# A change to a kernel

A Trainium2 kernel in raw Bass. Each change is traced through the code before it is run; then its result is given, and at the end why.

## The inputs

From the reference program:

~~~python
D_MODEL = 2048
BATCH = 1
SEQ = 256
DEPTH = 1
MLA_HEADS = 8
MLA_Q_RANK = 512
MLA_KV_RANK = 256
MLA_NOPE_DIM = 128
MLA_ROPE_DIM = 64
MLA_QK_DIM = MLA_NOPE_DIM + MLA_ROPE_DIM
MLA_V_DIM = 128
MLA_WIDTH = MLA_HEADS * MLA_V_DIM
ROPE_THETA = 10000.0
Q_BLOCK = 128
NEG_INF = -1e30
GLA_HEADS = 4
GLA_VALUE_DIM = D_MODEL // 2
GLA_KEY_DIM = GLA_VALUE_DIM // 2
GLA_HEAD_K = GLA_KEY_DIM // GLA_HEADS
GLA_HEAD_V = GLA_VALUE_DIM // GLA_HEADS
GLA_GATE_RANK = 16
GLA_GATE_TAU = 16.0
GLA_CHUNK = 64
MIX_WIDTH = MLA_WIDTH + GLA_VALUE_DIM
IN_SPLITS = (MLA_Q_RANK, MLA_KV_RANK, MLA_ROPE_DIM,
             GLA_KEY_DIM, GLA_KEY_DIM, GLA_VALUE_DIM, GLA_GATE_RANK, GLA_VALUE_DIM)
IN_COLS = sum(IN_SPLITS)
D_FF = -(-8 * D_MODEL // (3 * 256)) * 256
N_MOD = 6
RMS_EPS = 1e-6
N_MEM = 256
NSA_HEADS = 16
NSA_GROUPS = 4
NSA_HPG = NSA_HEADS // NSA_GROUPS
HEAD_DIM = 64
NSA_WIDTH = NSA_HEADS * HEAD_DIM
KV_WIDTH = NSA_GROUPS * HEAD_DIM
CMP_LEN = 32
CMP_STRIDE = 16
def setup_inputs(seed=0):
    out = dict(first_inputs(seed))
    for name, value in second_inputs(seed + 1).items():
        if name != "x":
            out[name + "_2"] = value
    return out
def setup_inputs(seed=0):
    import zlib
    import numpy as np
    out = dict(_drawn_inputs(seed))
    spreads = {}
    factors = {'g_pre_mix': 2.747,
     'g_post_mix': 4.431,
     'g_q': 8.0,
     'g_kv': 7.691,
     'g_gla': 15.135,
     'g_pre_ffn': 4.171,
     'g_post_ffn': 18.768,
     'rel_bias_2': 2.868,
     'ln_mix_pre_2': 4.563,
     'ln_mix_post_2': 4.875,
     'ln_x_pre_2': 5.249,
     'ln_x_post_2': 14.878,
     'ln_mem_2': 3.442,
     'ln_ffn_pre_2': 3.566,
     'ln_ffn_post_2': 17.056,
     'cmp_pe_2': 24.174,
     'pool_scale_2': 5.413}
    for name, (base, spread) in spreads.items():
        noise = np.random.default_rng([zlib.crc32(name.encode()), seed]).standard_normal(out[name].shape)
        drawn = base * np.exp(spread * noise) if base else spread * noise
        out[name] = __import__('jax').numpy.asarray(drawn.astype(out[name].dtype))
    for name, factor in factors.items():
        out[name] = (out[name] * factor).astype(out[name].dtype)
    return out
~~~

## The kernel

This version passes the check below. Parts that the changes do not touch are left out, as marked.

~~~python
from contextlib import ExitStack, contextmanager
import numpy as np
import concourse.bass as bass
from concourse import mybir
F32 = mybir.dt.float32
F32R = mybir.dt.float32r
I32 = mybir.dt.int32
U32 = mybir.dt.uint32
ACT = mybir.ActivationFunctionType
ALU = mybir.AluOpType
AX = mybir.AxisListType
P = 128
SEQ, D, RB = 256, 2048, 2
KT = D // P
EPS = 1e-6
NEG = -1e30
MH, QR, KVR, NOPE, ROPE, VD = 8, 512, 256, 128, 64, 128
# ... lines 18 to 22 left out
Z_CQ, Z_CKV, Z_KR = 0, QR, QR + KVR
Z_QG = Z_KR + ROPE
Z_KG = Z_QG + GKEY
# ... lines 26 to 29 left out
ZCH = [(Z_VG + 640, 400), (Z_QG, GKEY), (Z_KG, GKEY), (Z_VG, 320), (Z_VG + 320, 320), (0, 416), (416, 416), (Z_RG, 512), (Z_RG + 512, 512)]
ZN = len(ZCH)
NH, NG, HD = 16, 4, 64
HPG = NH // NG
KVW = NG * HD
CL, CS, CHID = 32, 16, 128
NCMP = (SEQ - CL) // CS + 1
NCMP0 = (P - CL) // CS + 1
POOLW = (2, 4, 8, 16)
PG, PGW = 4, 256
# ... lines 40 to 43 left out
Z2W = Z2_M + 2 * D
Z2N = 8
Z2_PARTS = [(0, Z2_M // Z2N), (Z2_M, 2 * D // Z2N)]
# ... lines 47 to 53 left out
def unit(u):
    i, par, r = u // 4, (u % 4) // 2, u % 2
    return 8 * (i // 4) + 4 * par + i % 4, i, par, r
# ... lines 57 to 99 left out
class Slabs:
    def __init__(self):
        self.raw = self.lin = 0
# ... lines 103 to 105 left out
    def loop(self, i, count, praw, plin, i0=0):
        assert praw % 4 == 0 and plin % 2 == 0
        r, n = self.raw, self.lin
        self.i, self.i0, self.praw, self.plin = i, i0, praw, plin
        yield
        assert self.raw == r + praw and self.lin == n + plin, (self.raw - r, self.lin - n)
        self.i = None
        self.praw = self.plin = 0
        self.raw += praw * (count - 1)
# ... lines 115 to 117 left out
    def raws(self, ahead=0):
        return self.plus(self.raw + ahead, self.praw)
    def lins(self, ahead=0):
        return self.plus(self.lin + ahead, self.plin)
    def landed(self):
        return self.plus(16 * (self.raw // 4 + 1), 4 * self.praw)
    def next(self, linear=True):
        self.raw += 1
        self.lin += linear
# ... lines 127 to 152 left out
def build(nc, A, out):
    ctx = ExitStack()
    with ctx:
        named = {}
        def S(name):
            if name not in named:
                named[name] = ctx.enter_context(nc.semaphore(name))
            return named[name]
# ... lines 161 to 167 left out
        raw = sb("raw", [P, 4, 2048])
        wh = sb("wh", [P, 2, 2048], F32R)
        wl = sb("wl", [P, 2, 2048], F32R)
        X = sb("X", [P, RB, D])
# ... lines 172 to 187 left out
        cT = sb("cT", [P, KT])
# ... lines 189 to 201 left out
        ROWB = at("ROWB", [P, RB, D], zb)
        MEM = at("MEM", [P, RB, D], xt0)
# ... lines 204 to 206 left out
        JUNK = at("JUNK", [P, D], zb + 4 * 8192)
# ... lines 208 to 210 left out
        ACC = at("ACC", [P, D], zb + 4 * 13408)
# ... lines 212 to 215 left out
        G = at("G", [P, D], misc)
        XN = at("XN", [P, RB, D], xt1)
# ... lines 218 to 282 left out
        assert base[0] <= nc.sbuf_usable_end, (base[0], nc.sbuf_usable_end)
        def NSPROB(k):
            return Z2[:, k, Z2_KV:Z2_KV + 512] if k < 2 else nprob[:, k - 2, :]
        def QT(i, par, r):
            c0 = 256 * (i % 4) + P * r
            return Z2[HD * par:HD * par + HD, i // 4, c0:c0 + P]
        def KT2(g, n):
            return Z2[HD * (g % 2):HD * (g % 2) + HD, g // 2, Z2_KV + 512:Z2_KV + 1536].rearrange("p (b c) -> p b c", b=2)[:, :, 0:n]
        def band(g):
            return Z2[:, g // 2, 3 * P * (g % 2):3 * P * (g % 2) + 3 * P]
        def TMPP(g):
            return Z2[:, g % 2, Z2_KV:Z2_KV + 512]
        xqT = at("xqT", [P, XH, SEQ], xt0)
        xp = at("xp", [P, 2, 512], xt0 + 4 * 1024)
        xpT = at("xpT", [P, 2, 512], xt0 + 4 * 2048)
        rel_d = nc.dram_tensor("rel_scratch", [NH, P, REL_W], F32, kind="Internal").ap()
        def kview(w, rows):
            return w.rearrange("(t p) n -> p t n", p=P)
        W = {k: kview(A[k], None) for k in (
            "w_ada", "w_in", "w_uq", "w_uk", "w_uv", "w_out", "w_ffn_gate", "w_ffn_up", "w_ffn_down", "w_in_2",
            "w_br_attn_2", "w_br_pool_2", "w_mix_out_2", "w_xq_2", "w_xkv_2", "w_xo_2", "w_gate_2", "w_up_2",
            "w_down_2")}
        wpool = A["w_pool_2"].rearrange("g (t p) n -> p g t n", p=P)
        block = ctx.enter_context(nc.Block())
        slab_done, hi_made, slab_used, chunk_out = S("slab_done"), S("hi_made"), S("slab_used"), S("chunk_out")
        landed = [S(f"slab_landed{k}") for k in range(4)]
        @block.sync
        def _(sp):
            st = Slabs()
            def slab(src, parts, linear=True):
                r = st.raw
                if r >= 4:
                    sp.wait_ge(slab_done, st.raws(-3))
                n = int(np.prod(parts))
                dst = raw[:, r % 4, 0:n]
                if len(parts) == 2:
                    dst = dst.rearrange("p (t n) -> p t n", t=parts[0])
                if len(parts) == 3:
                    dst = dst.rearrange("p (g t n) -> p g t n", g=parts[0], t=parts[1])
                sp.dma_start(dst, src).then_inc(landed[r % 4], 16)
                st.next(linear)
            def ada(v, k):
                slab(W["w_ada"][:, k, v * D:(v + 1) * D], (D,), False)
            def cols(w, s, c0, width):
                slab(W[w][:, 4 * s:4 * s + 4, c0:c0 + width], (4, width))
            def load(name, dst, src, **how):
                sp.dma_start(dst, src, **how).then_inc(S(name), 16)
            load("con_in", CON[:, :], A["const"])
            load("pos_in", posi[:, :], A["positions"].rearrange("(r p) -> p r", p=P), allow_slow_non_contiguous=True)
            load("mem_in", MEM[:, :, :], A["mem_2"].rearrange("(r p) n -> p r n", p=P))
            at_row = 0
            for name, n in (("g_pre_mix", 16), ("g_pre_ffn", 16), ("ln_mix_pre_2", 16), ("ln_x_pre_2", 16),
                            ("ln_mem_2", 16), ("ln_ffn_pre_2", 16), ("c", 16), ("g_q", 4), ("g_kv", 2),
                            ("pool_scale_2", 8)):
                load("vec_in", VROW[at_row:at_row + n, :], A[name].rearrange("(t p) -> t p", p=P))
                at_row += n
            load("vec_in", BROW[0:96, :], A["b_ada"].rearrange("(t p) -> t p", p=P))
            load("vec_in", BROW[96:112, :], A["g_post_mix"].rearrange("(t p) -> t p", p=P))
            load("vec_in", BROW[112:128, :], A["g_post_ffn"].rearrange("(t p) -> t p", p=P))
# ... lines 342 to 356 stand in the diff
                for c in range(ZK):
# ... lines 358 to 369 stand in the diff
                    load("gla_in", wgu[0:GR, :], A["w_gate_up"])
                    load("gla_in", wgu[GR:GR + 1, :], A["b_gate"].rearrange("(a n) -> a n", a=1))
                    load("gla_in", ggla[:, :], A["g_gla"].partition_broadcast(P))
            for n in range(ZR):
                cols("w_in", n % 4, *ZCH[ZK + n // 4])
                if n in ADA_SHIFT:
                    ada(2, ADA_SHIFT.index(n))
                if n in ADA_NEXT:
                    ada(3, ADA_NEXT.index(n))
            for c in range(3):
                cols("w_uq", 0, 512 * c, 512)
                ada(3, 4 + c)
            slab(W["w_uk"], (2, 1024))
            ada(3, 7)
            slab(W["w_uv"], (2, 1024))
            for k in range(8, KT):
                ada(3, k)
            for c in range(4):
                for s in range(4):
                    cols("w_out", s, 512 * c, 512)
                    ada(4, 4 * c + s)
            def ffn(gate, up, down, extra):
                def ada_row(q):
                    if extra and st.i is not None and st.praw == 16:
                        slab(W["w_ada"][:, bass.ds(st.i * 4 + q, 1), 5 * D:6 * D], (1, D), False)
                def part(w, j):
                    for s in range(4):
                        src = bass.ds(j * 512, 512) if st.i is not None else slice(j * 512, j * 512 + 512)
                        slab(W[w][:, 4 * s:4 * s + 4, src], (4, 512))
                def part_down(j):
                    for n in range(4):
                        src = bass.ds(j * 4, 4) if st.i is not None else slice(j * 4, j * 4 + 4)
                        slab(W[down][:, src, 512 * n:512 * n + 512], (4, 512))
                        if n % 2:
                            ada_row(2 + n // 2)
                part(gate, 0)
                part(up, 0)
                for first, last, per in ((0, FN_ADA, 16), (FN_ADA, FN - 1, 12)) if extra else ((0, FN - 1, 12),):
                    with sp.Fori(first, last) as i, st.loop(i, last - first, per, 12, first):
                        part(gate, i + 1)
                        ada_row(0)
                        part(up, i + 1)
                        ada_row(1)
                        part_down(i)
                part_down(FN - 1)
            ffn("w_ffn_gate", "w_ffn_up", "w_ffn_down", True)
            def z2_cols(first, count, c0, width):
                with sp.Fori(first, first + count) as i, st.loop(i, count, 8, 8, first):
                    for c in range(2):
                        for s in range(4):
                            slab(W["w_in_2"][:, 4 * s:4 * s + 4, bass.ds(i * (2 * width) + (c0 + c * width), width)], (4, width))
            z2_cols(0, 2, *Z2_PARTS[0])
            sp.wait_ge(S("x_added"), added("y1"))
            for k in range(2):
                load("cmp_in", w2s[:, k, :], A["cmp_w2_2"][k])
                load("cmp_in", perow[CS * k:CS * k + CS, :].rearrange("l (h d) -> l h d", h=2),
                     A["cmp_pe_2"][k].rearrange("(h l) d -> l h d", h=2))
            for k in range(2):
# ... lines 428 to 430 left out
            sp.wait_ge(S("rel_out"), 16)
# ... lines 432 to 434 left out
            slab(wpool, (4, 2, 256))
            cols("w_br_attn_2", 0, 0, 512)
            sp.wait_ge(S("n_scored"), UNITS)
# ... lines 438 to 444 left out
            sp.wait_ge(S("turned"), TURN0["att"] + TURN_N["att"])
# ... lines 446 to 451 left out
            sp.wait_ge(S("x_added"), added("mix"))
# ... lines 453 to 456 left out
            sp.wait_ge(S("x_added"), added("xo"))
            load("gain_in", G[:, :], A["ln_ffn_post_2"].partition_broadcast(P))
            rows = out.rearrange("(r p) n -> p r n", p=P)
            for c in range(4):
                sp.wait_ge(S("x_added"), added("y2", c))
                load("stored", rows[:, :, 512 * c:512 * c + 512], X[:, :, 512 * c:512 * c + 512])
            sp.wait_ge(S("stored"), 16 * 4)
        @block.scalar
        def _(act):
# ... lines 466 to 468 left out
            def hi(width=2048):
                act.wait_ge(landed[st.raw % 4], st.landed())
                if st.lin >= 2:
                    act.wait_ge(slab_used, st.lins(-1))
                act.activation(wh[:, st.lin % 2, 0:width], raw[:, st.raw % 4, 0:width], ACT.Copy).then_inc(hi_made, 1)
                st.next()
            def skip(n=1):
                for _ in range(n):
                    st.next(False)
# ... lines 478 to 494 left out
            def post_root(name):
                j = NORMS.index(name)
                act.wait_ge(S("squared"), RB * j + RB)
                f(nstat[:, j, 1, :], nstat[:, j, 0, :], ACT.Sqrt, "rooted", scale=1.0 / D, bias=eps[:, 0:1])
# ... lines 499 to 530 left out
            f(cT[:, :], vT[:, V_C:V_C + 16], ACT.Silu, "c_gated")
# ... lines 532 to 535 left out
            norm_stats("x", lambda r: X[:, r, :], D)
# ... lines 537 to 543 left out
            norm_stats("mem", lambda r: MEM[:, r, :], D)
# ... lines 545 to 554 left out
            def z_evac(c, done):
                c0, width = ZCH[c]
                act.wait_ge(slab_used, done)
                for r in range(RB):
                    act.activation(Z[:, r, c0:c0 + width], PB[z_banks(c)[r]][:, 0:width], ACT.Silu if c0 >= Z_RG else ACT.Copy)\
# ... lines 560 to 622 left out
            def latent(name):
                c0, n = {"cq": (Z_CQ, QR), "ckv": (Z_CKV, KVR)}[name]
                return lambda r: Z[:, r, c0:c0 + n]
# ... lines 626 to 684 left out
            for h in range(MH + 2):
# ... lines 686 to 692 left out
                if 0 <= g < MH:
                    act.wait_ge(S("maxed"), RB * (g + 1))
                    for r in range(RB):
                        part = prob[:, g % 2, P * r:P * (2 * r + 1)]
                        f(part, part, ACT.Exp, "exped", bias=mst[:, g % 4, 0, r:r + 1], accum_out=mst[:, g % 4, 1, r:r + 1])
# ... lines 698 to 726 left out
            def ffn(k, pre, after, more, gain=None):
                if k == 0:
                    norm_stats(pre, lambda r: X[:, r, :], D, after)
                    norm_rows(pre, lambda r: X[:, r, :], lambda r: ROWB[:, r, :])
                turn_hi(pre, XTh, gain=gain, between=hi)
                if k:
                    norm_stats(pre, lambda r: X[:, r, :], D, after)
# ... lines 734 to 777 left out
            norm_stats("z2", lambda r: X[:, r, :], D, "y1")
# ... lines 779 to 791 left out
            def z2_evac(n):
                part, k = n // Z2N, n % Z2N
                c0, width = Z2_PARTS[part]
                for r in range(RB):
                    act.wait_ge(S("first_row"), n - 3) if r == 0 else act.wait_ge(slab_used, first + 4 * (n - 3))
                    act.activation(Z2[:, r, c0 + width * k:c0 + width * k + width], PB[r][:, 0:width], ACT.Copy,
# ... lines 798 to 815 left out
            def merge_gate(c0, n):
                act.wait_ge(chunk_out, RB * (CHUNK0["zin2"] + Z2N + (c0 + n) // 512))
                for r in range(RB):
                    part = Z2[:, r, Z2_M + c0:Z2_M + c0 + n]
                    f(part, part, ACT.Sigmoid, "merge_gated")
            for m in range(STEPS):
# ... lines 822 to 837 left out
                if m == STEP_K:
                    act.wait_ge(S("nk_turned"), 2)
                    for p in range(2):
                        for b in range(2):
                            c0 = Z2_KV + 512 * (1 + b)
                            f(Z2[:, p, c0:c0 + SEQ], PB[4 + p][:, SEQ * b:SEQ * b + SEQ], ACT.Copy, "nk_out")
                    for r in range(RB):
                        f(Z2[:, r, Z2_GL:Z2_U], Z2[:, r, Z2_GL:Z2_U], ACT.Sigmoid, "gates_out")
                if m == STEP_CS[-1]:
                    for r in range(RB):
                        act.wait_ge(S("c_shifted"), r + 1)
                        part = pcs[:, r, :, 0:(NCMP0, NCMP)[r]]
                        f(part, part, ACT.Exp, "c_exped")
# ... lines 851 to 882 left out
            norm_stats("xq", lambda r: X[:, r, :], D, "mix")
# ... lines 884 to 914 left out
        def _(pe):
            st = Slabs()
            def turn(name, src, ready, groups=None, after=None):
                ready()
                for b in groups or range(TURN_N[name]):
# ... lines 920 to 922 left out
                    elif g >= 2:
# ... lines 924 to 940 left out
            def slab_mm(banks, kts, width, first, last, lhs=None, half=False, row_free=None):
                hi_t, lo_t = lhs or (XTh, XTl)
                pe.wait_ge(slab_done, st.raws(1))
# ... lines 944 to 948 left out
                    for q, k in enumerate(kts):
                        rows = slice(P * r, P * r + P)
                        out_ = PB[banks[r]][:, 0:width]
                        pe.matmul(out_, hi_t[:, k, rows], w[0][:, q, :], start=first and q == 0, stop=False)
                        pe.matmul(out_, hi_t[:, k, rows], w[1][:, q, :], start=False, stop=False)
                        mm = pe.matmul(out_, lo_t[:, k, rows], w[0][:, q, :], start=False, stop=last and q == n - 1)
                    if half and r == 0:
                        mm.then_inc(S("first_row"), 1)
                mm.then_inc(slab_used, 1)
                st.next()
            def chunk(c, kts, width, skip=(0, 0, 0, 0), free=None, turning=None, ready=None):
                if free is not None:
                    pe.wait_ge(chunk_out, free)
                elif c >= 2:
                    pe.wait_ge(chunk_out, RB * (c - 1))
                n = len(kts) // 4
                def part(s):
                    if ready:
                        ready(s)
                    slab_mm((2 * (c % 2), 2 * (c % 2) + 1), kts[4 * s:4 * s + 4], width, s == 0, s == n - 1)
                    for _ in range(skip[s]):
                        st.next(False)
                if turning:
                    turn_into(*turning[:3], part, *turning[3:])
                else:
                    for s in range(n):
                        part(s)
            ALL = list(range(KT))
            def mod_sum(v):
                pe.wait_ge(slab_done, st.raws())
                pe.wait_ge(S("mod_ready"), v + 6)
                for k in range(KT):
                    mm = pe.matmul(PB[7][:, k:k + 1], ACC[:, P * k:P * k + P], ones[:, 0:1], start=True, stop=True)
                mm.then_inc(S("mod_sum"), 1)
            def gain_rows(banks):
                for b in range(4):
                    if b >= len(banks):
                        pe.wait_ge(S("g_out"), gain_rows.n + b - 1)
                    for k in range(4):
                        mm = pe.matmul(PB[banks[b % len(banks)]][:, P * k:P * k + P],
                                       gT[:, 4 * b + k:4 * b + k + 1].broadcast_to([P, P]), ident, start=True, stop=True)
                    mm.then_inc(S("g_wide"), 1)
                gain_rows.n += 4
            gain_rows.n = 0
            pe.wait_ge(S("con_in"), 16)
            pe.wait_ge(S("vec_in"), 16 * 13)
            pe.transpose(PB[0][:, 0:126], VROW[0:126, :], ident[0:126, 0:126]).then_inc(S("vec_turned"), 1)
            pe.transpose(PB[1][:, 0:P], BROW[:, :], ident).then_inc(S("vec_turned"), 1)
            pe.wait_ge(S("rel_bias_in"), 32)
            pe.transpose(PB[2][0:BUCKETS, 0:NH], rb16[:, :], ident[0:NH, 0:NH]).then_inc(S("rel_turned"), 1)
            pe.wait_ge(S("rel_turned_out"), 1)
            pe.matmul(PB[3][0:NH, 0:SEQ], rbT[:, :], onehot[:, :], start=True, stop=True).then_inc(S("rel_made"), 1)
            turn("mem", lambda r, k: MEM[:, r, P * k:P * k + P], lambda: pe.wait_ge(S("mem_in"), 16))
            turned_ready("mem")
            turn("x", lambda r, k: XN[:, r, P * k:P * k + P], lambda: pe.wait_ge(S("normed"), RB))
            def mod_parts(q):
                pe.wait_ge(slab_done, st.raws())
                for v in range(2):
# ... lines 1007 to 1013 stand in the diff
            def xkv(n):
                c, s = XKV[n]
                slab_mm((6, 7), ALL[4 * s:4 * s + 4], 512, s == 0, s == 3, lhs=(MTh, MTl))
            pe.wait_ge(S("rel_row"), 1)
            pe.wait_ge(S("vec_out"), 2)
            for _ in range(4):
                st.next(False)
            turned_ready("x")
            xkv(0)
            for _ in range(4):
                st.next(False)
            for q in range(4):
                mod_parts(q)
                xkv(2 * q + 1)
                pe.wait_ge(S("x_lo"), 2 * q + 2)
                for c in range(ZK):
                    slab_mm(z_banks(c), ALL[4 * q:4 * q + 4], ZCH[c][1], q == 0, q == 3)
                    if q < 3 and c < 2:
                        st.next(False)
                        st.next(False)
                if q == 1:
                    pe.wait_ge(chunk_out, RB)
                    for b in range(2):
                        for k in range(2):
                            for r in range(RB):
                                h = 2 * b + k
                                mm = pe.transpose(PB[6 + b][:, SEQ * k + P * r:SEQ * k + P * r + P],
                                                  TMP[:, r, XD * h:XD * h + XD], ident)
                        mm.then_inc(S("xk_turned"), 1)
                if q < 3:
                    st.next(False)
                    if q == 1:
                        pe.wait_ge(S("xk_out"), 2)
                    xkv(2 * q + 2)
                    for _ in range(3):
                        st.next(False)
            def a_turn():
                pe.wait_ge(chunk_out, RB * 3)
                for r in range(RB):
                    mm = pe.transpose(PB[6][0:GR, P * r:P * r + P], Z[:, r, Z_AG:Z_RG], ident)
                mm.then_inc(S("a_turned"), 1)
            def gate():
                pe.wait_ge(chunk_out, RB * 5)
                pe.wait_ge(S("gla_in"), 48)
                pe.wait_ge(S("a_out"), 2)
                for r in range(RB):
                    pe.matmul(PB[4 + r][:, :], aT[:, P * r:P * r + P], wgu[:, :], start=True, stop=True).then_inc(S("gate_in"), 1)
            def cumulated():
                pe.wait_ge(S("log_a"), RB)
                for bank, within in ((6, tri), (4, rev)):
                    for r in range(RB):
                        pe.matmul(PB[bank + r][:, :], within, la[:, r, :], start=True, stop=True).then_inc(S("cum"), 1)
            def decayed_whole():
                pe.wait_ge(S("edec_out"), RB)
                for h in range(GH):
                    for r in range(RB):
                        n = NCH * h + 2 * r
                        mm = pe.matmul(PB[4][:, n:n + 2], la[:, r, GK * h:GK * h + GK], tri[:, CH - 1:P:CH], start=True, stop=True)
                mm.then_inc(S("cum"), 1)
            def qk_turn():
# ... lines 1074 to 1076 left out
                for b in range(4):
                    c0 = (Z_QG, Z_KG)[b % 2]
                    for k in range(2):
                        for r in range(RB):
                            h = 2 * (b // 2) + k
                            mm = pe.transpose(PB[QK_BANK[b]][:, SEQ * k + P * r:SEQ * k + P * r + P],
                                              Z[:, r, c0 + GK * h:c0 + GK * h + GK], ident)
# ... lines 1084 to 1123 left out
            for n in range(ZR):
# ... lines 1125 to 1128 left out
                if n in ADA_SHIFT or n in ADA_NEXT:
                    st.next(False)
# ... lines 1131 to 1159 left out
            for c in range(3):
                chunk(CHUNK0["uq"] + c, [0, 1, 2, 3], 512)
                st.next(False)
            pe.wait_ge(S("gla_done"), RB * GH)
            pe.wait_ge(slab_done, st.raws(1))
# ... lines 1165 to 1175 left out
            st.next()
            st.next(False)
            pe.wait_ge(slab_done, st.raws(1))
# ... lines 1179 to 1190 left out
            st.next()
            st.next(False)
# ... lines 1193 to 1199 left out
            for t in range(MH + 3):
# ... lines 1201 to 1228 left out
                if t == MH + 1:
                    for _ in range(7):
                        st.next(False)
# ... lines 1232 to 1252 left out
            def ffn(k, pre):
                b0 = RB * FN * k
                y0 = 8 * (FN + 1) * k
                def gate_up(j):
                    for half in range(2):
# ... lines 1258 to 1268 left out
                        if st.praw == 16:
                            st.next(False)
# ... lines 1271 to 1280 left out
                def down(j):
                    pe.wait_ge(S("hid_lo"), j * 2 + (b0 + 2))
                    for n in range(4):
# ... lines 1284 to 1293 left out
                        if st.praw == 16 and n % 2:
                            st.next(False)
# ... lines 1296 to 1323 left out
            def raw_turn(b):
# ... lines 1325 to 1327 left out
                for k in range(2):
                    for r in range(RB):
                        c0 = Z2_KV + KVW * (b // 2) + HD * (2 * (b % 2) + k)
                        cols = slice(SEQ * k + P * r, SEQ * k + P * r + P)
                        pe.transpose(PB[4 + b][0:HD, cols], Z2[:, r, c0:c0 + HD], ident)
                        mm = pe.matmul(PB[4 + b][HD:2 * HD, cols], Z2[:, r, c0:c0 + HD], ident, start=True, stop=True)
# ... lines 1334 to 1341 left out
            def compressed():
                pe.wait_ge(S("gelued"), 2)
                for par in range(2):
                    mm = pe.matmul(PB[6][HD * par:HD * par + HD, 0:NG // 2 * NCMP].rearrange("p (q n) -> p q n", q=NG // 2),
                                   w2s[:, 0, :], hidT[:, 0, :].rearrange("p (q g n) -> p g q n", g=2, n=NCMP)[:, par, :, :],
# ... lines 1347 to 1363 left out
            def key_turn():
                pe.wait_ge(S("nq_out"), 4)
                pe.wait_ge(chunk_out, RB * (CHUNK0["zin2"] + 6))
                for p in range(2):
                    for b in range(2):
                        for r in range(RB):
                            c0 = Z2_KV + 512 * (1 + b) + P * p
                            mm = pe.transpose(PB[4 + p][:, SEQ * b + P * r:SEQ * b + P * r + P], Z2[:, r, c0:c0 + P], ident)
                    mm.then_inc(S("nk_turned"), 1)
            def scores(u):
                h, i, par, r = unit(u)
# ... lines 1375 to 1379 left out
                pe.matmul(PB[2 + u % 2][:, 0:2 * nk].rearrange("p (b n) -> p b n", b=2), QT(i, par, r), KT2(g, nk),
                          start=True, stop=True).then_inc(S("n_scored"), 1)
            def cmp_scores(r):
                pe.wait_ge(S("nq_out"), 4)
                n_c = (NCMP0, NCMP)[r]
                for u in range(r, UNITS, RB):
                    h, i, par, _ = unit(u)
                    c0 = 16 * (8 * r + i)
                    mm = pe.matmul(PB[7 - par][:, c0:c0 + n_c], QT(i, par, r), kcT[HD * par:HD * par + HD, h // HPG // 2, 0:n_c],
# ... lines 1389 to 1410 left out
            def weighted(u):
                h, i, par, r = unit(u)
# ... lines 1413 to 1419 left out
                for b in range(2):
                    for k in range(r + 1):
                        c0 = Z2_KV + KVW * (3 + 2 * b) + HD * g
                        blk_ = b * (r + 1) + k
                        pe.matmul(PB[7][:, HD * b:HD * b + HD], pT[:, u % 2, P * blk_:P * blk_ + P],
                                  Z2[:, k, c0:c0 + HD], start=k == 0, stop=k == r)
                pe.matmul(PB[7][:, 2 * HD:3 * HD], pcT[:, 2 * r + h // 8, :], vcb[:, h // 8, h % 8, :], start=True, stop=True)\
                    .then_inc(S("n_pv"), 1)
            def pool_mix(g):
# ... lines 1429 to 1431 left out
                elif g == 2:
# ... lines 1433 to 1435 left out
                for t in range(2):
                    c0 = Z2_U + PGW * g + P * t
                    bank = PB[POOL_BANK[g]]
                    pe.matmul(bank[:, SEQ * t:SEQ * t + SEQ], Z2[:, 0, c0:c0 + P], band(g)[:, 0:SEQ], start=True, stop=False,
                              skip_group_check=True)
                    pe.matmul(bank[:, SEQ * t + P:SEQ * t + SEQ], Z2[:, 1, c0:c0 + P], band(g)[:, SEQ:], start=False,
# ... lines 1442 to 1474 left out
            pe.wait_ge(slab_done, st.raws(1))
# ... lines 1476 to 1485 left out
            st.next()
# ... lines 1487 to 1543 left out
        def _(dve):
# ... lines 1545 to 1548 left out
            def lo(width=2048):
                dve.wait_ge(hi_made, st.lins(1))
                tt(wl[:, st.lin % 2, 0:width], raw[:, st.raw % 4, 0:width], f32(wh[:, st.lin % 2, 0:width]),
                   ALU.subtract).then_inc(slab_done, 1)
                st.next()
            def ada(k, k0=None):
                dve.wait_ge(landed[st.raw % 4], st.landed())
                if st.raw or st.i is not None:
                    dve.wait_ge(slab_done, st.raws())
                w = raw[:, st.raw % 4, :]
                if k0 is not None:
                    ins = dve.scalar_tensor_tensor(ACC[:, :], w, cT[:, bass.ds(k0 + k, 1)], ACC[:, :], ALU.mult, ALU.add)
                elif k == 0:
                    ins = dve.tensor_scalar(ACC[:, :], w, cT[:, 0:1], None, ALU.mult)
                else:
                    ins = dve.scalar_tensor_tensor(ACC[:, :], w, cT[:, k:k + 1], ACC[:, :], ALU.mult, ALU.add)
                ins.then_inc(slab_done, 1)
                st.next(False)
            def mod_fin(v):
# ... lines 1568 to 1571 left out
                elif v == 4:
# ... lines 1573 to 1616 left out
                        if b:
                            rest(b - 1)
                        if between and b in (4, 6, 8):
                            between()
                else:
                    for b in range(n):
                        rest(b) if gain is None else gained_rest(b)
                        if between and b in (3, 5, 7):
                            between()
            def norm_row2(name):
                j = NORMS.index(name)
                norm_inv(name)
                dve.wait_ge(S("rooted_inv"), j + 1)
                dst = XN if name == "x" else ROWB
                dve.tensor_scalar(dst[:, 1, :], X[:, 1, :], nstat[:, j, 2, 1:2], None, ALU.mult).then_inc(S("normed"), 1)
            def weigh(name, c):
                m = 4 * RB * POST.index(name) + RB * c
                for r in range(RB):
                    dve.wait_ge(S("part_sq"), m + r + 1)
                    y = ROWB[:, r, 512 * c:512 * c + 512]
                    tt(y, y, G[:, 512 * c:512 * c + 512], ALU.mult).then_inc(S("weighed"), 1)
            def add_normed(name):
                j, q = NORMS.index(name), POST.index(name)
                dve.wait_ge(S("part_sq"), 4 * RB * (q + 1))
                dve.tensor_reduce(nstat[:, j, 0, :], psq[:, q, :, :], AX.X, ALU.add).then_inc(S("squared"), RB)
                weigh(name, 3)
                norm_inv(name)
                dve.wait_ge(S("rooted_inv"), j + 1)
                dve.wait_ge(S("weighed"), 4 * RB * (q + 1))
                for c in range(4):
                    for r in range(RB):
                        x, y = (t[:, r, 512 * c:512 * c + 512] for t in (X, ROWB))
                        dve.scalar_tensor_tensor(x, y, nstat[:, j, 2, r:r + 1], x, ALU.mult, ALU.add).then_inc(S("x_added"), 1)
            dve.memset(eps[:, :], EPS).then_inc(S("zeroed"), 1)
            dve.memset(one[:, :], 1.0).then_inc(S("zeroed"), 1)
            dve.wait_ge(S("con_in"), 16)
            dve.wait_ge(S("pos_in"), 16)
            link(dve.tensor_copy(posf[:, :], posi[:, :]))
            a, t, m = (ropes[:, k, :, :, :] for k in range(3))
            for r in range(RB):
                for k in range(2):
                    link(dve.tensor_scalar(a[:, r, k, :], invf, posf[:, r:r + 1], None, ALU.mult))
            for k in range(2):
                link(dve.tensor_scalar(t[:, :, k, :], a[:, :, k, :], 1.0 / (2.0 * np.pi), 0.25 if k == 0 else 0.0, ALU.mult, ALU.add))
            link(dve.tensor_scalar(m, t, MAGIC, None, ALU.add))
            link(dve.tensor_scalar(t, m, -MAGIC, None, ALU.add))
            for q, part in enumerate(TWO_PI_PARTS):
                src, dst = ((a, m), (m, a), (a, m))[q]
                link(dve.scalar_tensor_tensor(dst, t, -part, src, ALU.mult, ALU.add))
            link(dve.tensor_scalar(m[:, :, 0, :], m[:, :, 0, :], np.pi / 2, None, ALU.add))
            dve.tensor_scalar(ang[:, :, :, :], m, 3.1415925, -3.1415925, ALU.min, ALU.max).then_inc(S("angle"), 1)
            for k in range(2):
                dve.wait_ge(S("vec_turned"), k + 1)
                n = (126, P)[k]
                dve.tensor_copy((vT, bT)[k][:, 0:n], PB[k][:, 0:n]).then_inc(S("vec_out"), 1)
            dve.wait_ge(S("rel_turned"), 1)
            dve.tensor_copy(rbT[:, :], PB[2][0:BUCKETS, 0:NH]).then_inc(S("rel_turned_out"), 1)
            dve.wait_ge(S("rel_made"), 1)
# ... lines 1675 to 1696 stand in the diff
                        ins.then_inc(slab_done, 1)
                st.next(False)
            ada_part.n = 0
            def mod_part(q):
                cols = slice(4 * q, 4 * q + 4)
                dve.wait_ge(S("mod_sum"), 2 * q + 2)
                tt(modA[:, 0, cols], mod_at(q)[:, 0:4], bT[:, cols], ALU.add).then_inc(S("mod_ready"), 1)
                link(tt(mtmp[:, cols], mod_at(q)[:, 4:8], bT[:, KT + 4 * q:KT + 4 * q + 4], ALU.add))
                dve.scalar_tensor_tensor(modA[:, 1, cols], mtmp[:, cols], 1.0, vT[:, V_PRE_MIX + 4 * q:V_PRE_MIX + 4 * q + 4],
                                         ALU.add, ALU.mult).then_inc(S("mod_ready"), 1)
            def h_gained(q):
                dve.wait_ge(S("turn_free"), TURN0["x"] + TURN_N["x"])
                dve.wait_ge(S("mod_ready"), 2 * q + 2)
                for b in (2 * q, 2 * q + 1):
                    for kt in (2 * b, 2 * b + 1):
                        ins = dve.tensor_scalar(XG[:, kt, :], XS[:, kt, :], modA[:, 1, kt:kt + 1], modA[:, 0, kt:kt + 1],
                                                ALU.mult, ALU.add)
                    ins.then_inc(S("gained"), 1)
            def h_lo(q):
                for b in (2 * q, 2 * q + 1):
                    dve.wait_ge(S("gained"), b + 1)
                    dve.wait_ge(S("turn_hi"), HI0["x"] + b + 1)
                    part = slice(2 * b, 2 * b + 2)
# ... lines 1720 to 1731 stand in the diff
                mod_part(q)
                h_gained(q)
                h_lo(q)
                for c in range(ZK):
# ... lines 1736 to 1747 stand in the diff
                dve.tensor_copy(aT[0:GR, :], PB[6][0:GR, 0:SEQ]).then_inc(S("a_out"), 2)
            def log_a():
                for r in range(RB):
                    dve.wait_ge(S("log1p"), r + 1)
                    dve.scalar_tensor_tensor(la[:, r, :], PB[4 + r][:, :], 0.0, kd[:, r, :], ALU.min, ALU.subtract)\
                        .then_inc(S("log_a"), 1)
            def q_decayed():
                dve.wait_ge(S("einv_out"), RB)
                for r in range(RB):
                    q = Z[:, r, Z_QG:Z_KG]
                    dve.scalar_tensor_tensor(q, q, GK ** -0.5, eb[:, r, :], ALU.mult, ALU.mult).then_inc(S("decayed"), 1)
            def k_decayed():
                for r in range(RB):
                    k = Z[:, r, Z_KG:Z_VG]
                    dve.wait_ge(S("edec_out"), r + 1)
                    tt(kd[:, r, :], k, kd[:, r, :], ALU.mult).then_inc(S("k_decayed"), 1)
                    dve.wait_ge(S("k_decayed"), r + 1)
                    tt(k, k, einv[:, r, :], ALU.mult).then_inc(S("decayed"), 1)
            def masked():
                for b in range(2):
                    dve.wait_ge(S("gla_scored"), b + 1)
                    for k in range(2):
                        for r in range(RB):
                            ins = dve.copy_predicated(attT[:, 2 * b + k, r, :], tri.bitcast(U32),
                                                      PB[6 + b][:, SEQ * k + P * r:SEQ * k + P * r + P])
                    ins.then_inc(S("att_masked"), 1)
            def state_steps(pair):
                dve.wait_ge(S("state_add"), pair + 1)
                for m in range(6 * pair, 6 * pair + 6):
                    h, n = m // 3, m % 3
                    bank, half = state_at(h, n)
                    src = PB[bank][:, GV * half:GV * half + GV]
                    if n == 0:
                        dve.tensor_copy(states[:, h, 0, :], src).then_inc(S("stated"), 1)
                    else:
                        dve.wait_ge(S("stated"), m)
                        dve.scalar_tensor_tensor(states[:, h, n, :], states[:, h, n - 1, :], decay[:, h, n:n + 1], src,
                                                 ALU.mult, ALU.add).then_inc(S("stated"), 1)
            for n in range(ZR):
                lo(4 * ZCH[ZK + n // 4][1])
                if n == 2:
                    a_out()
                if n == 5:
                    log_a()
                if n == 7:
                    q_decayed()
                if n == 8:
                    k_decayed()
                if n == 9:
                    link(dve.memset(attT[:, :, :, :], 0.0))
                if n == 11:
                    masked()
                if n == 13:
                    state_steps(0)
                if n == 15:
                    state_steps(1)
                if n == 20:
                    norm_inv("cq")
# ... lines 1806 to 1875 left out
            def ada_lo():
                ada(next(scale_f))
# ... lines 1878 to 1888 left out
            def ffn(k, pre, gain, shift, more):
# ... lines 1890 to 1930 left out
                if k == 0:
                    link(dve.memset(ACC[:, :], 0.0))
# ... lines 1933 to 1989 left out
            def biased(u):
                h, i, par, r = unit(u)
# ... lines 1992 to 2008 left out
            def cmp_shifted():
# ... lines 2010 to 2012 left out
                for r in range(RB):
                    n = (NCMP0, NCMP)[r]
                    c0 = (P - 1 + CL, CL - 1)[r]
                    part, top = pcs[:, r, :, 0:n], cst[:, 0, r, :]
                    for par in range(2):
                        def heads(ap):
                            return ap.rearrange("p (a q b) c -> p a q b c", q=2, b=4)[:, :, par, :, :]
                        link(tt(heads(part), PB[7 - par][:, P * r:P * r + P].rearrange("p (a b c) -> p a b c", a=2, b=4)[:, :, :, 0:n],
                                heads(REL[:, :, c0:c0 + CS * (n - 1) + 1:CS]), ALU.add))
                    link(dve.tensor_reduce(top, part, AX.X, ALU.max))
                    link(dve.tensor_scalar(top, top, -1e29, None, ALU.max))
                    tt(part, part, top.unsqueeze(2).broadcast_to([P, NH, n]), ALU.subtract).then_inc(S("c_shifted"), 1)
# ... lines 2025 to 2031 left out
            def cmp_weighed():
                dve.wait_ge(S("gates_out"), RB)
                dve.wait_ge(S("c_exped"), RB)
                for r in range(RB):
                    part, den, wt = pcs[:, r, :, 0:(NCMP0, NCMP)[r]], cst[:, 1, r, :], cst[:, 2, r, :]
                    link(dve.tensor_reduce(den, part, AX.X, ALU.add))
# ... lines 2038 to 2040 left out
                    tt(part, part, wt.unsqueeze(2).broadcast_to([P, NH, (NCMP0, NCMP)[r]]), ALU.mult).then_inc(S("c_prob"), 1)
            def gathered(u):
                h, i, par, r = unit(u)
# ... lines 2044 to 2099 left out
            def merge(c):
# ... lines 2101 to 2103 left out
                for r in range(RB):
                    ga, gp = (Z2[:, r, Z2_M + D * k + 512 * c:Z2_M + D * k + 512 * c + 512] for k in range(2))
# ... lines 2106 to 2150 left out
def kernel(**inputs):
# ... lines 2152 to 2156 left out
    drop = ("w_ada", "b_ada", "g_pre_mix", "g_post_mix", "w_in", "g_q", "w_uq", "g_kv", "w_uk", "w_uv", "w_gate_up", "b_gate",
# ... lines 2158 to 2162 left out
    A = {name: nc.dram_tensor(f"in_{name}", a.shape, mybir.dt.from_np(a.dtype), kind="ExternalInput").ap()
         for name, a in host.items()}
    out = nc.dram_tensor("out_x", (SEQ, D), F32, kind="ExternalOutput").ap()
    build(nc, A, out)
    r = run_bass_kernel_spmd(nc, [{f"in_{name}": a for name, a in host.items()}], core_ids=[0])
    return r.results[0]["out_x"].reshape(1, SEQ, D)
~~~

## The check

Each version is built for the chip and then run in the instruction-level simulator with its race detector on. The run must end, and the outputs must be finite and agree with the reference within bounds. A version can fail by a data race, a semaphore race, a deadlock, NaN or inf, wrong values, a read of memory that it has not written, or a refusal by the build. The simulator fills memory that was never written with NaN and refuses most reads of bytes that still belong to an earlier tile. The race detector takes semaphore waits and drains, with what follows from them, as order. Queue order serves between TensorE's matmuls and transposes, except in the row-tile case below; on another engine it does not order a compute instruction's write after an earlier compute instruction's read, whatever the distance. It also counts as data races, when nothing orders them, two engines on one PSUM bank and 32-partition quadrant, reads included; two matmuls from different row tiles of one tiling mode into one bank and quadrant; and two Pool instructions in which different Q7 cores both read or both write the same 16 partitions, the cores being counted from each operand's start partition. A wait on an engine's compute instruction covers its earlier compute instructions. Most reads of SBUF or PSUM bytes last written under another tensor's name are refused, padding included.

## Change 1, to the kernel above

~~~diff
--- before.py
+++ after.py
@@ -342,15 +342,21 @@
             load("rel_bias_in", rb16[:, :], A["rel_bias_2"])
             load("rel_bias_in", onehot[:, :], A["onehot"])
             load("x_in", X[:, :, :], A["x"].rearrange("(r p) n -> p r n", p=P))
-            def ada_part(v, q, s):
-                slab(W["w_ada"][:, 4 * s:4 * s + 4, v * D + 512 * q:v * D + 512 * q + 512], (4, 512), False)
+            def ada_part(q, s):
+                r = st.raw
+                if r >= 4:
+                    sp.wait_ge(slab_done, st.raws(-3))
+                for t in range(2):
+                    both = W["w_ada"][:, 2 * s + t, 0:2 * D].rearrange("p (v n) -> p v n", v=2)[:, :, 512 * q:512 * q + 512]
+                    sp.dma_start(raw[:, r % 4, 1024 * t:1024 * t + 1024].rearrange("p (v n) -> p v n", v=2), both)\
+                        .then_inc(landed[r % 4] if t else S("half_landed"), 16)
+                st.next(False)
             def xkv(n):
                 c, s = XKV[n]
                 cols("w_xkv_2", s, 512 * c, 512)
-            for v in range(2):
-                for s in range(4):
-                    ada_part(v, 0, s)
-                if v == 0:
+            for s in range(8):
+                ada_part(0, s)
+                if s == 3:
                     xkv(0)
             for q in range(4):
                 xkv(2 * q + 1)
@@ -358,12 +364,12 @@
                     cols("w_in", q, *ZCH[c])
                     if q < 3 and c < 2:
                         for s in range(2 * c, 2 * c + 2):
-                            ada_part(0, q + 1, s)
+                            ada_part(q + 1, s)
                 if q < 3:
-                    ada_part(1, q + 1, 0)
+                    ada_part(q + 1, 4)
                     xkv(2 * q + 2)
-                    for s in range(1, 4):
-                        ada_part(1, q + 1, s)
+                    for s in range(5, 8):
+                        ada_part(q + 1, s)
                 if q == 1:
                     sp.wait_ge(S("rel_row"), 1)
                     sp.wait_ge(S("angle"), 1)
@@ -1007,7 +1013,7 @@
                     for k in range(4):
                         o = mod_at(q)[:, 4 * v + k:4 * v + k + 1]
                         for par in range(2):
-                            c0 = 512 * (2 * v + par) + P * k
+                            c0 = 512 * (2 * par + v) + P * k
                             mm = pe.matmul(o, ACC[:, c0:c0 + P], ones[:, 0:1], start=q == 0 and par == 0, stop=par == 1,
                                            skip_group_check=True)
                     mm.then_inc(S("mod_sum"), 1)
@@ -1675,22 +1681,17 @@
             dve.tensor_copy(relrow[:, 0:SEQ], PB[3][0:NH, 0:SEQ]).then_inc(S("rel_row"), 1)
             dve.memset(relrow[:, SEQ:REL_W], NEG).then_inc(S("rel_row"), 1)
             dve.wait_ge(S("c_gated"), 1)
-            def ada_part(v, q, s):
-                dve.wait_ge(landed[st.raw % 4], st.landed())
-                for t in range(4):
-                    part = ACC[:, 512 * (2 * v + t % 2):512 * (2 * v + t % 2) + 512]
-                    w, c = raw[:, st.raw % 4, 512 * t:512 * t + 512], cT[:, 4 * s + t:4 * s + t + 1]
-                    if s == 0 and t < 2:
+            def ada_part(q, s):
+                for t in range(2):
+                    dve.wait_ge(S("half_landed"), 16 * (8 * q + s + 1)) if t == 0 else dve.wait_ge(landed[st.raw % 4], st.landed())
+                    part = ACC[:, 1024 * t:1024 * t + 1024]
+                    w, c = raw[:, st.raw % 4, 1024 * t:1024 * t + 1024], cT[:, 2 * s + t:2 * s + t + 1]
+                    if s == 0:
                         ins = dve.tensor_scalar(part, w, c, None, ALU.mult)
                     else:
-                        if t == 0:
-                            dve.wait_ge(S("ada_step"), ada_part.n)
-                        elif t == 1:
-                            dve.wait_ge(slab_done, st.raws())
-                        else:
-                            dve.wait_ge(S("ada_step"), ada_part.n - 1)
+                        dve.wait_ge(S("ada_step"), ada_part.n) if t == 0 else dve.wait_ge(slab_done, st.raws())
                         ins = dve.scalar_tensor_tensor(part, w, c, part, ALU.mult, ALU.add)
-                    if t < 3:
+                    if t == 0:
                         ins.then_inc(S("ada_step"), 1)
                         ada_part.n += 1
                     else:
@@ -1720,12 +1721,12 @@
                     tt(XTl[:, part, :], XG[:, part, :], f32(XTh[:, part, :]), ALU.subtract).then_inc(S("x_lo"), 1)
             turn_lo("mem", MTh, MTl, gain=vT[:, V_LN_MEM:V_LN_MEM + KT])
             for s in range(4):
-                ada_part(0, 0, s)
+                ada_part(0, s)
                 if s == 1:
                     norm_row2("x")
             lo()
-            for s in range(4):
-                ada_part(1, 0, s)
+            for s in range(4, 8):
+                ada_part(0, s)
             norm_inv("mem")
             for q in range(4):
                 lo()
@@ -1736,12 +1737,12 @@
                     lo(4 * ZCH[c][1])
                     if q < 3 and c < 2:
                         for s in range(2 * c, 2 * c + 2):
-                            ada_part(0, q + 1, s)
+                            ada_part(q + 1, s)
                 if q < 3:
-                    ada_part(1, q + 1, 0)
+                    ada_part(q + 1, 4)
                     lo()
-                    for s in range(1, 4):
-                        ada_part(1, q + 1, s)
+                    for s in range(5, 8):
+                        ada_part(q + 1, s)
             def a_out():
                 link(dve.memset(aT[:, :], 1.0))
                 dve.wait_ge(S("a_turned"), 1)
~~~

### Trace

1. The diff, hunk by hunk.
   - Sync engine: `ada_part(v, q, s)` becomes `ada_part(q, s)`. One slab now holds two row tiles (2s, 2s+1) of both shift and scale columns, brought by two DMAs of 1024 columns each. The first increments the new `S("half_landed")`, the second `landed[r % 4]`.
   - Sync engine, order: eight slabs `s = 0..7` for q = 0 with `xkv(0)` after s = 3; then 2+2 slabs, slab 4, `xkv`, slabs 5..7.
   - Tensor engine: the ACC column of a matmul becomes `512 * (2 * par + v) + P * k`.
   - Vector engine: two instructions per slab over 1024 columns instead of four over 512, with new waits on `half_landed`, `landed`, `ada_step` and `slab_done`.
   - Vector engine, order: two hunks follow the new slab order.

2. Slab order and counts. Is every queue still in step? For q = 0 the sync engine issues 4 ada slabs, `xkv(0)`, 4 ada slabs. The vector engine does `ada_part` 0..3, `lo()`, then 4..7. The tensor engine skips 4, runs `xkv(0)`, skips 4. For q < 3 the chain is two ada slabs after c = 0, two after c = 1, one, `xkv`, three; the tensor engine's skips are 2, 2, 1, 3. The raw index, its slot `r % 4` and the `slab_done` count advance once per slab on all three, as `st.next(False)` and the one `ins.then_inc(slab_done, 1)` show. Counts agree.

3. Shapes and legality of the new DMAs. `W["w_ada"][:, 2 * s + t, 0:2 * D]` is [128, 4096]; 2s+t runs 0..15 and KT is 16. The rearranged view is [128, 2, 2048], sliced to [128, 2, 512] at 512q. The destination is raw columns 1024t..1024t+1023 seen as [128, 2, 512]. The two halves tile one 2048-column slot exactly, and no byte is outside. Each run is 512 contiguous fp32 values and partitions stay in dim 0. Legal.

4. Values. Half t of slab s holds row tile 2s+t, and the scalar is `cT[:, 2 * s + t:2 * s + t + 1]`, which matches. The result goes to `ACC[:, 1024 * t:...]`, with v = 0 in the first 512 columns and v = 1 in the next. The tensor engine reads `512 * (2 * par + v) + P * k`: par = 1, v = 0, k = 0 gives 1024, the start of odd tiles' shift part. Summing par 0 and 1 covers all 16 tiles. The arithmetic is right.

5. ACC hazards on the vector engine. Slab s = 0 writes both halves with `tensor_scalar`. At s = 1, t = 0, the wait is `ada_step >= ada_part.n` = 1, the increment of s = 0, t = 0, so the read-modify-write of columns 0..1023 is ordered. At t = 1 the wait `slab_done >= st.raws()` covers slab 0's t = 1 and every earlier slab. At s = 7 of q = 0, `ada_part.n` is 7 and seven increments have been made. At q = 1, s = 0 overwrites ACC after `mod_part(0)`, whose wait `mod_sum >= 2` covers the tensor engine's reads, so that old reader is ordered too.

6. Slot reuse. Can a DMA into slot r % 4 overtake a reader? From r = 4 the guard is `sp.wait_ge(slab_done, st.raws(-3))`, that is r - 3 slabs done, which includes slab r - 4. Its slab_done increment sits on the t = 1 instruction, and a wait on it covers the t = 0 read. Both halves are issued after that one guard. Closed.

7. `landed`. Per slab it still gains 16, from the second half alone, and the reader waits `st.landed()`, for instance 16 for r = 0 and 32 for r = 4. The DMA of r = 4 is issued only after slab 0 is done, hence after the wait for 16 was passed, so one DMA at a time is outstanding on each of these four semaphores. Sound for the second half.

8. `half_landed`. Is the same true of the one new semaphore? The vector engine's wait for k = 8q + s is `half_landed >= 16 * (k + 1)`. For q = 0 the sync engine reaches raw slabs r = 0, 1, 2, 3 with `if r >= 4` false, so it issues the first halves of s = 0, 1, 2 and 3 with no wait between them. All four DMAs increment `half_landed` by 16.

9. Tracing the first wait. It asks for 16 while up to 64 increments may be coming from four DMAs. The Trainium skill's DMA page states that a DMA's 16 is a sum of up to 16 engine completions that finish independently, that completion is not FIFO per issuing engine, and that two in-flight DMAs sharing a semaphore let a later one's early completions fill an earlier one's count; it asks for one semaphore per in-flight slot. Twelve increments of s = 0 plus four of s = 1 meet the wait while four engines' rows of slab 0 are still on the way.

10. Does another line close it? The wait on `landed[0]` comes only at t = 1, after the t = 0 instruction has been issued, and it concerns the second half's DMA. The sync engine has no wait on `half_landed`. No vector wait before t = 0 of s = 0 involves slab 0: `c_gated` and the `mem` turning concern other buffers. Nothing orders the first half's arrival except that ambiguous count.

11. A middle and a last trip. For q = 1, slabs s = 0 and 1 are adjacent, then a `w_in` chunk, then 2 and 3, so with four slots two ada slabs can be outstanding and the count 16 * 9 is again open to s = 1's increments. For q = 3 (k = 24..31), s = 5, 6, 7 are adjacent, so k = 29 is open in the same way; only the final count, 512, needs every increment. The fault recurs for most slabs.

12. Comparison with other DMA semaphores that several loads share. `vec_in` is waited for at 16 * 13, the whole of its loads; `rel_bias_in` at 32 of two loads; `gla_in` at 48 of three; those waits need every increment. The four `landed` semaphores exist per slot. The new one alone is waited for at partial totals with successors outstanding.

13. Weighing. Order, shapes, slot reuse, ACC chaining and values all hold. The one fault is the shared completion semaphore, met at the first ada slab's t = 0 wait on every schedule, since s = 1 to 3 are issued unconditionally behind s = 0. Its consequence would be an unordered read of `raw`, but the fault itself is a wait that different increments can satisfy, so a semaphore race is the expected first report, a data race on `raw` the second candidate.

Verdict before the run: it fails with a semaphore race (chance of passing: 6 in 100).

### Result

The version failed with a semaphore race.

~~~text
SemaphoreRace: DVE (I-10674) waits for semaphore $114 half_landed >= 16, which can be met by SP (I-170) (incremented it to 16) and also by SP (I-176) (incremented it to 64): on hardware the wait may pass after either.
~~~

## Trying a fix

Steps 8 and 9 found this. In the message, SP (I-170) is the first half for s = 0 and SP (I-176) the one for s = 3, whose total reaches 64; DVE (I-10674) is the first t = 0 wait. Each raw slot needs its own half count, as `landed` has.

~~~diff
--- before.py
+++ after.py
@@ -350,5 +350,5 @@
                     both = W["w_ada"][:, 2 * s + t, 0:2 * D].rearrange("p (v n) -> p v n", v=2)[:, :, 512 * q:512 * q + 512]
                     sp.dma_start(raw[:, r % 4, 1024 * t:1024 * t + 1024].rearrange("p (v n) -> p v n", v=2), both)\
-                        .then_inc(landed[r % 4] if t else S("half_landed"), 16)
+                        .then_inc(landed[r % 4] if t else S(f"half_landed{r % 4}"), 16)
                 st.next(False)
             def xkv(n):
@@ -1684,5 +1684,9 @@
             def ada_part(q, s):
                 for t in range(2):
-                    dve.wait_ge(S("half_landed"), 16 * (8 * q + s + 1)) if t == 0 else dve.wait_ge(landed[st.raw % 4], st.landed())
+                    if t == 0:
+                        ada_part.halves[st.raw % 4] += 1
+                        dve.wait_ge(S(f"half_landed{st.raw % 4}"), 16 * ada_part.halves[st.raw % 4])
+                    else:
+                        dve.wait_ge(landed[st.raw % 4], st.landed())
                     part = ACC[:, 1024 * t:1024 * t + 1024]
                     w, c = raw[:, st.raw % 4, 1024 * t:1024 * t + 1024], cT[:, 2 * s + t:2 * s + t + 1]
@@ -1699,4 +1703,5 @@
                 st.next(False)
             ada_part.n = 0
+            ada_part.halves = [0] * 4
             def mod_part(q):
                 cols = slice(4 * q, 4 * q + 4)
~~~

A slot's next first half is issued only after `slab_done` covers the slab four earlier, so its increments follow the wait on that slot's previous half. The list counts only ada slabs: slot 0 asks for 16 at r = 0 and 32 at r = 8, skipping `xkv(0)` at r = 4. Three more semaphores are needed, which should fit. A second fault hidden behind the first is the remaining, smaller risk. Chance of passing: 88 in 100.

The patched version passed the check.

The run confirms the repair: each raw slot's first halves have their own count, and the race is gone, and the check finds no second fault behind it; the patched version was not run on a chip. The patch cures the fault. It adds no wait, and both halves of several slabs may still be loaded ahead, so nothing of the change is given up beyond three more semaphores. No other printed line needs the same mend.

## Why change 1 failed

A wait for a partial count of DMA increments is sound only if every increment that it does not count is ordered after the wait, or after the increments that it counts. That DMAs finish engine by engine and need not complete in issue order is on the DMA page of the Trainium skill. Before the change each ada slab was one DMA on its slot's `landed` semaphore, waited for before any read. The kernel could read stale data on a chip too: that page reports stale reads on trn2 from this pattern in one test program.

The trace in hindsight. Steps 8 to 10 decided it, and the run of the patched version bears them out. Step 10's remark on the `mem` turning rests partly on left-out lines. Step 7 already held the remedy: its argument for one outstanding DMA per slot is what the patched version applies to the first halves. Step 11 counts too few for q = 1: with four slots, s = 1, one `w_in` slab and s = 2 can all be issued before the wait for s = 0 has passed, so three ada slabs can be outstanding, not two.

To carry over. When a slab's load is split into two DMAs and the new half gets its own semaphore, count how many DMAs can be in flight on it at each partial wait: with several slots loaded ahead, one semaphore per slot, as the existing `landed` list has, is one way to keep the later increments after the wait.
